# A change to a kernel

A Trainium2 kernel in raw Bass. Each change is traced through the code before it is run; then its result is given, and at the end why.

## The inputs

From the reference program:

~~~python
D_MODEL = 1024
BATCH = 1
SEQ = 256
DEPTH = 2
DEC_BATCH = 8
DEC_SEQ = 8
PAST_LEN = 2048
PAGE_SIZE = 128
N_MIXERS = 2
N_LAYERS_A = (DEPTH + 1) // 2
N_LAYERS_B = DEPTH // 2
A_HEADS = 8
A_KEY = 128
A_VAL = D_MODEL // A_HEADS
B_HEADS = 4
B_KEY = D_MODEL // 2 // B_HEADS
B_VAL = D_MODEL // B_HEADS
B_GATE_RANK = 16
B_GATE_NORMALIZER = 16.0
CHUNK = 16
MEM_LEN = 256
X_HEADS = 4
X_HEAD_DIM = D_MODEL // X_HEADS
N_EXPERTS = 16
N_GROUPS = 4
EXPERTS_PER_GROUP = N_EXPERTS // N_GROUPS
TOP_K = 2
D_EXPERT = 512
DN_ALPHA = (2 * DEPTH) ** 0.25
DN_BETA = (8 * DEPTH) ** -0.25
LN_EPS = 1e-5
RMS_EPS = 1e-6
A_IN = 2 * A_HEADS * A_KEY + A_HEADS * A_VAL + D_MODEL
B_IN = 2 * B_HEADS * B_KEY + B_HEADS * B_VAL + D_MODEL + B_GATE_RANK
kernel_name = "hgrn2_gla_memxattn_grouped_moe_step"
F32 = jnp.float32
_drawn_inputs = setup_inputs
def setup_inputs(seed: int = 0) -> dict:
    key = jax.random.key(seed)
    ks = iter(jax.random.split(key, 32))
    def nrm(shape, scale):
        return jax.random.normal(next(ks), shape, F32) * scale
    D = D_MODEL
    return {
        "x_prompt": nrm((BATCH, SEQ, D), 1.0),
        "x_sample": nrm((DEC_BATCH, DEC_SEQ, D), 1.0),
        "state_hgrn": nrm((N_LAYERS_A, DEC_BATCH, A_HEADS, A_KEY, A_VAL), 0.5),
        "state_gla": nrm((N_LAYERS_B, DEC_BATCH, B_HEADS, B_KEY, B_VAL), 1.0),
        "cache_mem_k": nrm((DEPTH, DEC_BATCH, MEM_LEN, X_HEADS, X_HEAD_DIM), 1.0),
        "cache_mem_v": nrm((DEPTH, DEC_BATCH, MEM_LEN, X_HEADS, X_HEAD_DIM), 1.0),
        "mem_prompt": nrm((BATCH, MEM_LEN, D), 1.0),
        "hgrn_w_in": nrm((N_LAYERS_A, D, A_IN), D ** -0.5),
        "hgrn_lb_logits": nrm((DEPTH + 1, A_HEADS * A_KEY), 0.1),
        "hgrn_norm_g": 1.0 + nrm((N_LAYERS_A, A_VAL), 0.02),
        "hgrn_w_out": nrm((N_LAYERS_A, A_HEADS * A_VAL, D), DN_BETA * (A_HEADS * A_VAL) ** -0.5),
        "gla_w_in": nrm((N_LAYERS_B, D, B_IN), D ** -0.5),
        "gla_w_gk2": nrm((N_LAYERS_B, B_GATE_RANK, B_HEADS * B_KEY), B_GATE_RANK ** -0.5),
        "gla_b_gk2": nrm((N_LAYERS_B, B_HEADS * B_KEY), 0.02),
        "gla_norm_g": 1.0 + nrm((N_LAYERS_B, B_VAL), 0.02),
        "gla_w_out": nrm((N_LAYERS_B, B_HEADS * B_VAL, D), DN_BETA * (B_HEADS * B_VAL) ** -0.5),
        "xattn_w_q": nrm((DEPTH, D, D), D ** -0.5),
        "xattn_w_kv": nrm((DEPTH, D, 2 * D), D ** -0.5),
        "xattn_w_o": nrm((DEPTH, D, D), DN_BETA * D ** -0.5),
        "router_w": nrm((D, N_EXPERTS), D ** -0.5),
        "router_bias": nrm((N_EXPERTS,), 0.01),
        "moe_w_gate": nrm((DEPTH, N_EXPERTS, D, D_EXPERT), D ** -0.5),
        "moe_w_up": nrm((DEPTH, N_EXPERTS, D, D_EXPERT), D ** -0.5),
        "moe_w_down": nrm((DEPTH, N_EXPERTS, D_EXPERT, D), DN_BETA * D_EXPERT ** -0.5),
        "ln_g": 1.0 + nrm((DEPTH, 3, D), 0.02),
        "ln_b": nrm((DEPTH, 3, D), 0.02),
    }
def setup_inputs(seed=0):
    import zlib
    import numpy as np
    out = dict(_drawn_inputs(seed))
    spreads = {}
    factors = {'hgrn_norm_g': 3.232, 'gla_b_gk2': 6.455, 'gla_norm_g': 8.0}
    for name, (base, spread) in spreads.items():
        noise = np.random.default_rng([zlib.crc32(name.encode()), seed]).standard_normal(out[name].shape)
        drawn = base * np.exp(spread * noise) if base else spread * noise
        out[name] = __import__('jax').numpy.asarray(drawn.astype(out[name].dtype))
    for name, factor in factors.items():
        out[name] = (out[name] * factor).astype(out[name].dtype)
    return out
~~~

## The kernel

This version passes the check below. Parts that the changes do not touch are left out, as marked.

~~~python
from contextlib import ExitStack
import concourse.bass as bass
from concourse import mybir
F32 = mybir.dt.float32
F32R = mybir.dt.float32r
I32 = mybir.dt.int32
U32 = mybir.dt.uint32
ACT = mybir.ActivationFunctionType
ALU = mybir.AluOpType
AX_X = mybir.AxisListType.X
P = 128
D = 1024
KT = D // P
LAYERS = 2
PROMPT = 256
SAMPLES, SAMPLE_T = 8, 8
NT = PROMPT + SAMPLES * SAMPLE_T
# ... lines 18 to 24 left out
ALPHA = (2 * LAYERS) ** 0.25
# ... lines 26 to 28 left out
NR, NH = 4, 3
NB = 512
GCH = 24
KV_BLOCKS = (6, 2)
IN_BLOCKS = (8, 6)
BLOCKS0 = KV_BLOCKS[0] + IN_BLOCKS[0] + 6
BLOCKS1 = BLOCKS0 + KV_BLOCKS[1] + IN_BLOCKS[1] + 6
MOE_ORDER = []
for _e in range(EPG):
    MOE_ORDER += [("gate", _e, 0), ("gate", _e, 1), ("up", _e, 0), ("up", _e, 1)]
    if _e:
        MOE_ORDER += [("down", _e - 1, 0), ("down", _e - 1, 1)]
MOE_ORDER += [("down", EPG - 1, 0), ("down", EPG - 1, 1)]
# ... lines 42 to 49 stand in the diff
    return KV_BLOCKS[0] if l == 0 else BLOCKS0 + KV_BLOCKS[1]
def kv_outs(l):
    return 16 * (KV_BLOCKS[0] + l * KV_BLOCKS[1]) // 2
def block_kind(l, n):
# ... lines 54 to 60 left out
CHUNKS0 = 2 * BLOCKS0 + KV_CHUNKS
CHUNKS1 = 2 * BLOCKS1 + 2 * KV_CHUNKS
def chunk_no(db):
    k = 2 * db
    for l in range(LAYERS):
        if db >= first_block(l) + IN_BLOCKS[l] + 4:
            k += KV_CHUNKS
    return k
def keys_no(l):
    return chunk_no(first_block(l) + IN_BLOCKS[l] + 3) + 2
def in_end(l):
    return chunk_no(first_block(l) + IN_BLOCKS[l])
# ... lines 73 to 78 left out
def split_limit(db):
    l = 0 if db < BLOCKS0 else 1
    if db < first_block(l) + IN_BLOCKS[l]:
# ... lines 82 to 84 left out
def slot_of(k):
    return (k - CHUNKS0) % NR if k < CHUNKS0 else (k - CHUNKS1) % NR
# ... lines 87 to 92 left out
def moe_loads_of(l, j):
    r = j % MR
    return (dense_loads(r, CHUNKS0 if l == 0 else CHUNKS1) if r < NR else 0) + j // MR + 1
# ... lines 96 to 98 left out
def side_start(i):
    return 4 if isinstance(i, int) and i == 0 else i * SIDES + 5
# ... lines 101 to 104 left out
def side_order(first, last):
    out = [(1 if first else -1, "cw", 0)]
    for j, (what, n) in sorted(SIDE.items()):
        if (what == "own" and not first) or (what in ("ix", "t") and last):
# ... lines 109 to 111 left out
def x_rows(db):
    n = KT // len(X_AFTER)
    return range(X_AFTER.index(db) * n, X_AFTER.index(db) * n + n) if db in X_AFTER else ()
# ... lines 115 to 130 left out
def decoder_step(nc, a):
    with ExitStack() as ctx:
# ... lines 133 to 136 left out
        with nc.sbuf_tensor("raw", [P, NR, 4, NB], F32) as raw:
            pass
        w_lo = sb("w_lo", [P, NR, 4, NB], F32R)
# ... lines 140 to 150 left out
        before = sb("before", [P, P])
# ... lines 152 to 185 left out
        ps = ctx.enter_context(nc.psum_tensor("ps", [P, 8, 512], F32))
# ... lines 187 to 194 left out
        for l in range(LAYERS):
            H, V, VB, _ = mixer_shape(l)
            own = {"q": ([P, H, NT], F32), "k": ([P, H, NT], F32), "b": ([P, H, NT], F32), "e": ([P, 4, H, NT], F32),
# ... lines 198 to 226 left out
        st_moe = stage("moe", {
# ... lines 228 to 254 left out
        x_go = sem("x_go")
# ... lines 256 to 311 left out
        def block_source(db):
            if db < KV_BLOCKS[0]:
                return a["xattn_w_kv"][db // 4], (db % 4) * NB
            l = 0 if db < BLOCKS0 else 1
            if db < first_block(l):
                return a["xattn_w_kv"][1], (4 + db - first_block(1)) * NB
            n = db - first_block(l)
# ... lines 319 to 327 left out
        def _(sp):
            def load(k, groups, src, dst=None):
                l = 0 if k < CHUNKS0 else 1
                n = k - NR - keys_no(l)
                if k >= CHUNKS0 and k - CHUNKS0 < NR:
# ... lines 333 to 335 left out
                elif k >= NR:
                    sp.wait_ge(w_used, at(k - NR + 1, groups, GCH))
# ... lines 338 to 346 left out
            def dense(first, last, groups):
                for k in range(first, last):
                    l = 0 if k < CHUNKS0 else 1
                    n = k - keys_no(l)
                    if 0 <= n < KV_CHUNKS:
                        kind, n = ("k", n) if n < BATCHES else ("v", n - BATCHES + NH)
                        load(k, groups, memory(l, kind, n), raw[:, slot_of(k)].rearrange("p (t u) c -> p t u c", u=2))
                        if (kind, n) == ("k", 3):
                            values(l, 0)
                        elif (kind, n) == ("k", BATCHES - 1):
                            values(l, 1)
                            values(l, 2)
                        elif (kind, n) == ("v", 4):
                            sp.wait_ge(at_sc, 4 * l + 3)
                            values(l, 5)
                    else:
                        k2 = k - l * KV_CHUNKS - (KV_CHUNKS if n >= KV_CHUNKS else 0)
                        w, col = block_source(k2 // 2)
                        load(k, groups, chunk_of(w, col, k2 % 2))
                        if n == KV_CHUNKS + 1:
                            sp.wait_ge(at_sc, 4 * l + 4)
                            for n in range(6, BATCHES):
                                values(l, n)
            def group(l, base, groups, g, first):
                order = [4, 5, 6, 7, 0, 1, 2, 3] + list(range(MR, GCH)) if first else range(GCH)
                for j in order:
# ... lines 373 to 375 left out
                    if isinstance(g, int):
# ... lines 377 to 380 left out
                    if first and NR <= j < MR:
                        sp.wait_ge(at_ol, 4 * (l + 1))
                    elif first and j < NR:
                        sp.wait_ge(w_used, at(base - NR + j + 1, groups, GCH))
# ... lines 385 to 398 left out
            dense(3, 2 * KV_BLOCKS[0], None)
# ... lines 400 to 402 left out
            done = 2 * KV_BLOCKS[0]
            for l in range(LAYERS):
                H, V, VB, _ = mixer_shape(l)
# ... lines 406 to 414 left out
                        sp.wait_ge(hd_qp, 2)
                    sp.dma_start(m["states"][h % 3], s_in[:, h].rearrange("b k v -> k b v")).then_inc(s0_in[h % 3], 16)
                if l == 1:
                    for part in range(2):
# ... lines 419 to 429 stand in the diff
                state_in(1)
                dense(in_end(l), in_end(l) + NR, groups)
                state_in(2)
                done = in_end(l) + NR
# ... lines 434 to 442 left out
                dense(done, last, groups)
                done = last
                group(l, last, 0 if groups is None else groups, 0, True)
                sp.wait_ge(rt_n, l + 1)
                nl = sp.value_load(n_last[0:1, 0:1], min_val=3, max_val=11)
                with sp.Fori(1, nl) as i:
                    group(l, last, i if groups is None else groups + i, i % GROUPS, False)
                group(l, last, nl if groups is None else groups + nl, GROUPS - 1, False)
                groups = nl + 1 if groups is None else groups + nl + 1
            sp.wait_ge(mo[1]["out"], nl * 16 + 16)
# ... lines 453 to 460 left out
        def _(pool):
# ... lines 462 to 471 left out
            nc.gpsimd.sem_inc(ident_made, 1)
# ... lines 473 to 517 left out
            nc.gpsimd.sem_inc(consts, 1)
            def kv_store(db):
                par = db % 2
                l, c = divmod(db if db < KV_BLOCKS[0] else 4 + 4 + db - first_block(1), 4)
                pool.wait_ge(evac[par], db // 2 + 1)
                dst = a["mem_k_prompt" if c < 2 else "mem_v_prompt"][l, 0].rearrange("(t p) h d -> p t (h d)", p=P)
                pool.dma_start(dst[:, :, (c % 2) * NB:(c % 2 + 1) * NB], kv_staged(db)).then_inc(kv_out[par], 16)
            for db in range(KV_BLOCKS[0]):
                kv_store(db)
            def load_ln(q):
                if q == 3:
                    pool.wait_ge(mo[0]["z"], nl * 3 + 5)
                    nc.gpsimd.sem_inc(x_go, 1)
# ... lines 531 to 534 left out
            def tables(l):
# ... lines 536 to 557 left out
                nc.gpsimd.sem_inc(hd_tab, 1)
# ... lines 559 to 597 left out
            def head_mask(l, h):
                n = 8 * l + h
                pool.wait_ge(hd_kl, n + 1)
                if h:
                    pool.wait_ge(hd_us, us_done(l, h))
                    pool.wait_ge(hd_carry, min(n + 2, 8 * l + mixer_shape(l)[0]))
                nc.gpsimd.tensor_tensor(masked_keys(l)[0:96], high_low_keys(l)[0:96].bitcast(F32).unsqueeze(2).to_broadcast([96, 2, 4, P]),
# ... lines 605 to 613 stand in the diff
                head_levels(l, 0)
                head_levels(l, 1)
                for nb in range(IN_BLOCKS[l]):
                    if block_kind(l, nb)[0] == "v":
                        db = first_block(l) + nb
# ... lines 619 to 636 left out
                    pool.dma_start(x_rows_out[l][1 + t * P:1 + t * P + live(t), :], x[0:live(t), t, :]).then_inc(ln_in, 16)
                pool.dma_start(x_rows_out[l][0:1, :], x[P - 1:P, 2, :]).then_inc(ln_in, 16)
                pool.wait_ge(ln_in, rows_kept(l))
                load_ln(3 * l + 2)
                s = mo[l]
                def gather(i):
                    pool.wait_ge(s["read"], side_start(i) + (3 if isinstance(i, int) else 2))
                    pool.wait_ge(s["xa"], i + 1)
# ... lines 645 to 661 stand in the diff
        def _(act):
            splits = [0]
            def split(k, groups):
                r = slot_of(k)
# ... lines 666 to 675 left out
                nc.scalar.activation(hi_at(hi_slot(k)), raw_at(r), ACT.Copy).then_inc(w_high, 1)
            def split_expert(l, j, g, first):
                base = CHUNKS0 if l == 0 else CHUNKS1
                act.wait_ge(loaded[j % MR], at(16 * moe_loads_of(l, j), g, 16 * GCH // MR))
                act.wait_ge(w_used, at(base if first and j < MH else base + j - MH + 1, g, GCH))
                nc.scalar.activation(hi_at(j % MH), raw_at(j % MR), ACT.Copy).then_inc(w_high, 1)
            def split_next(n, g):
# ... lines 683 to 685 left out
                nc.scalar.activation(hi_at(hi_slot(k)), raw_at(slot_of(k)), ACT.Copy).then_inc(w_high, 1)
# ... lines 687 to 694 left out
            def transposed(u, hi, tiles, kts):
                for kt in kts:
                    act.wait_ge(xt_ps, 8 * u + kt + 1)
                    nc.scalar.activation(hi[:, kt, 0:tiles * P], ps[:, turn_bank(u, kt), 0:tiles * P], ACT.Copy).then_inc(xt_h, 1)
            def tile_rstd(q, t):
# ... lines 700 to 703 left out
                nc.scalar.activation(rs, rs, ACT.Exp, scale=-0.5).then_inc(ln_rstd, 1)
            def turned(u, t):
                n = live(t)
                per = NB // n
                for half in range(KT // per):
                    act.wait_ge(xt_ps, turns(u, t) + half + 1)
                    nc.scalar.activation(xt_hi[:, per * half:per * (half + 1), t * P:t * P + n],
                                         ps[:, turn_bank0(u, t) + half, :].rearrange("p (k s) -> p k s", s=n), ACT.Copy).then_inc(xt_h, 1)
            def layer_norm(q, u, moe=False):
                def rows_hi(t):
                    act.wait_ge(ln_done, norms(q) + t + 1)
                    nc.scalar.activation(st_moe["xn_hi"][:, t, :], x[:, t, :], ACT.Copy).then_inc(mo[q // 3]["xh"], 1)
# ... lines 716 to 728 left out
            def gate_exps(l, c):
# ... lines 730 to 734 left out
                nc.scalar.activation(e[:, 1, hs, :], e[:, 0, hs, :], ACT.Exp, scale=-gs)
                nc.scalar.activation(e[:, 3, hs, :], e[:, 3, hs, :], ACT.Exp, scale=gs)
                nc.scalar.activation(e[:, 2, hs, :], b, ACT.Exp, scale=gs)
                nc.scalar.activation(e[:, 0, hs, :], e[:, 0, hs, :], ACT.Exp, scale=gs)
                nc.scalar.activation(m["dc"][:, hs, 0:NCH], b[:, :, CH - 1:PROMPT:CH], ACT.Exp, scale=gs)
                nc.scalar.activation(m["dc"][:, hs, NCH:NCH + 8], b[:, :, PROMPT + 7:NT:8], ACT.Exp, scale=gs).then_inc(hd_e, 1)
            def head_keys(l, h):
                m, n = st_mix[l], l * 8 + h
                act.wait_ge(hd_tr, n + 1)
                nc.scalar.activation(m["kt"][:, n % 2], ps[:, 2, 0:PROMPT], ACT.Copy).then_inc(hd_kt, 1)
                if h:
                    act.wait_ge(hd_km, n)
                nc.scalar.activation(high_low_keys(l)[0:96], ps[0:96, 2, PROMPT:2 * PROMPT].rearrange("p (f k) -> p f k", f=2), ACT.Copy).then_inc(hd_kh, 1)
            def head_rows(l, h):
                V, m, n = mixer_shape(l)[1], st_mix[l], l * 8 + h
                act.wait_ge(hd_in, n + 1)
                nc.scalar.activation(m["os"][:, 0], ps[:, 5, 0:2 * V], ACT.Copy).then_inc(hd_os, 1)
            def head_mid(l, h):
# ... lines 753 to 756 left out
                nc.scalar.activation(m["st"][:, n % 2, 0:V], ps[:, 3, 0:V], ACT.Copy).then_inc(hd_mid, 1)
# ... lines 758 to 765 left out
            def head_norm(l, h):
# ... lines 767 to 771 left out
                nc.scalar.activation(m["rn"][:], ps[:, 4, 0:NT], ACT.Ln, bias=eps[:, 0:1], scale=1.0 / V).then_inc(hd_ln, 1)
                act.wait_ge(hd_ln, n + 1)
                nc.scalar.activation(m["rn"][:], m["rn"][:], ACT.Exp, scale=-0.5).then_inc(hd_r, 1)
                act.wait_ge(hd_y, n + 1)
                nc.scalar.activation(xt_hi[:, h * VB:(h + 1) * VB, 0:NT], m["y"][:], ACT.Copy).then_inc(hd_hi, 1)
            nc.scalar.preload_act_table_set("natural_log_exp_and_others")
            def memory_rows(t, half):
                act.wait_ge(xt_ps, 4 * t + 2 * half + 2)
                nc.scalar.activation(st_kv["mem_hi"][:, 4 * half:4 * half + 4, t * P:(t + 1) * P], ps[:, 4 + 2 * t + half, :].rearrange("p (k s) -> p k s", s=P),
                                     ACT.Copy).then_inc(xt_h, 2)
            def first_piece(kc):
                act.wait_ge(first_in[kc] if kc < 3 else loaded[slot_of(0)], 16)
                nc.scalar.activation(hi_at(hi_slot(0))[:, kc, :], raw_at(slot_of(0))[:, kc, :], ACT.Copy).then_inc(first_high if kc < 3 else w_high, 1)
# ... lines 785 to 793 left out
            for db in range(KV_BLOCKS[0]):
# ... lines 795 to 797 left out
                block_out(db, None, kv_staged(db), ps[:, 4 * par:4 * par + 2, :], ACT.Copy).then_inc(evac[par], 1)
# ... lines 799 to 801 left out
            nc.scalar.activation(r_hi[:], router[:], ACT.Copy).then_inc(rt_w, 1)
# ... lines 803 to 805 left out
            for l in range(LAYERS):
# ... lines 807 to 812 left out
                def decay_args():
                    act.wait_ge(mx_lr, 1)
                    nc.scalar.activation(m["lr_t"], ps[0:16, 7, 0:NT], ACT.Copy).then_inc(mx_lrc, 1)
# ... lines 816 to 818 left out
                def decay_logs():
                    act.wait_ge(mx_lrc, 5)
                    nc.scalar.activation(m["b"][:], m["b"][:], ACT.Exp, scale=-1.0).then_inc(mx_lrc, 1)
                    act.wait_ge(mx_lrc, 6)
                    nc.scalar.activation(m["b"][:], m["b"][:], ACT.Ln, bias=1.0).then_inc(mx_ln, 1)
                for nb in range(IN_BLOCKS[l]):
# ... lines 825 to 834 left out
                    elif kind == "v":
# ... lines 836 to 842 left out
                        nc.scalar.activation(m["v"][64:P, 2, c * NB:(c + 1) * NB], ps[0:64, 4 * par + 2, :], ACT.Copy).then_inc(v_high, 1)
# ... lines 844 to 851 left out
                    else:
                        if kind == "q":
                            gate_exps(1, 0)
                        block_out(db, groups, m[kind][:], four, ACT.Copy,
                                  scale=float(P) ** -0.5 if kind == "q" else 1.0).then_inc(evac[par], 1)
# ... lines 857 to 866 left out
                db = first_block(l) + IN_BLOCKS[l]
# ... lines 868 to 874 left out
                for c in range(2):
                    d2 = db + 2 + c
                    b4 = 4 * (d2 % 2)
                    block_out(d2, groups, t_["q"][:, 4 * c:4 * c + 4, :], ps[:, b4:b4 + 4, 0:PROMPT], ACT.Copy)
                    nc.scalar.activation(t_["qs"][:, 4 * c:4 * c + 4, :, 0:8], ps[:, b4:b4 + 4, PROMPT:NT].rearrange("p c (b i) -> p c b i", b=8),
                                         ACT.Copy).then_inc(evac[d2 % 2], 1)
                def keys_out(n):
                    for s in (0, 2):
# ... lines 883 to 885 left out
                        nc.scalar.activation(t_["kt"][:, n % KT_SLOTS, 2 * s:2 * s + 2, :], ps[:, key_bank(n, s), :].rearrange("p (b m) -> p b m", b=2),
                                             ACT.Copy).then_inc(at_ka, 1)
                def exps(t, banks):
                    act.wait_ge(at_max, 4 * l + t + 1)
                    s = ps[:, banks:banks + 2, :].rearrange("p a (b m) -> p (a b) m", b=2)
                    for hh in range(XH):
                        ins = nc.scalar.activation(t_["p"][:, t, hh, :], s[:, hh, :], ACT.Exp,
                                                   bias=t_["mx"][:, t, hh:hh + 1], scale=float(D // XH) ** -0.5,
                                                   accum_out=t_["sum"][:, t, hh:hh + 1])
                    ins.then_inc(at_exp, 1)
                def prompt_pt(r):
                    act.wait_ge(at_pt, 8 * l + r + 1)
                    nc.scalar.activation(t_["pt"][:, r % 2, :, (r // 2) * P:(r // 2 + 1) * P],
                                         ps[:, (0, 1, 6, 7)[r], :].rearrange("p (h q) -> p h q", h=XH), ACT.Copy).then_inc(at_pta, 1)
                def samples_pt(r):
                    act.wait_ge(at_pt, 8 * l + 4 + 2 * r + 1)
                    nc.scalar.activation(t_["pts"][:, r, 0], ps[:, 6 - 2 * r, :].rearrange("p (h s) -> p h s", h=XH), ACT.Copy).then_inc(at_pta, 1)
                def rows_out(r):
# ... lines 904 to 907 left out
                    nc.scalar.activation(t_["rows"][:, r, 0:NB], ps[:, 6 - 2 * r, :], ACT.Copy).then_inc(at_ona, 1)
                def rows_back(r):
                    act.wait_ge(at_ot, 2 * l + r + 1)
                    nc.scalar.activation(xt_hi[:, :, PROMPT + 32 * r:PROMPT + 32 * r + 32].rearrange("p k (b i) -> p k b i", b=4),
                                         ps[:, 2 + 4 * r:4 + 4 * r, :].rearrange("p a (k b i) -> p (a k) b i", k=4, b=4)[:, :, :, 0:8],
                                         ACT.Copy).then_inc(at_oh, 1)
# ... lines 914 to 928 left out
                for c in range(2):
                    act.wait_ge(at_pv, 2 * l + c + 1)
                    nc.scalar.activation(xt_hi[:, 4 * c:4 * c + 4, 0:PROMPT], ps[:, 2 - 2 * c:4 - 2 * c, :].rearrange("p a (b q) -> p (a b) q", b=2),
                                         ACT.Copy).then_inc(at_oh, 1)
# ... lines 933 to 945 left out
                m, s = st_moe, mo[l]
# ... lines 947 to 950 left out
                nc.scalar.activation(m["rt"][:], ps[0:EXPERTS, 4, 0:TILES * P], ACT.Copy).then_inc(rt_c, 1)
                act.wait_ge(rt_ps, 2 * l + 2)
                nc.scalar.activation(m["sc"][:].rearrange("p t e -> p (t e)"), ps[:, 5, 0:TILES * EXPERTS], ACT.Exp, scale=-1.0).then_inc(rt_e, 1)
                for j in range(2, MH):
                    split_expert(l, j, g0, True)
                def side(i, what, n, k, bank_no=7):
                    if what in ("own", "ix"):
# ... lines 958 to 960 left out
                    if what == "cw":
                        nc.scalar.activation(m["cw"][:], bank[:, 0:EPG], ACT.Copy).then_inc(s["read"], 1)
                    elif what == "g":
                        nc.scalar.activation(m["xg"][:, n * NB:(n + 1) * NB], bank, ACT.Copy).then_inc(s["read"], 1)
                    else:
                        nc.scalar.activation(xt_hi[:, 4 * n:4 * n + 4, 0:P], bank.rearrange("p (k s) -> p k s", k=4), ACT.Copy).then_inc(s["xgh"], 1)
                def row_sums(i):
                    act.wait_ge(s["z"], i * 3)
                    nc.scalar.activation(m["aside"][:], x[:, 0, :], ACT.Copy, scale=-1.0 / D, accum_out=mean_var[:, 0, 0:1]).then_inc(s["zs"], 1)
                    act.wait_ge(s["zs"], i * 4)
                    nc.scalar.activation(m["aside"][:], x[:, 0, :], ACT.Square, bias=mean_var[:, 0, 0:1], accum_out=mean_var[:, 0, 1:2]).then_inc(s["zs"], 1)
                def row_rstd(i):
                    act.wait_ge(s["zs"], i * 4 + 1)
# ... lines 974 to 986 stand in the diff
                            if j == GU_LAST[e]:
                                act.wait_ge(w_used, at(base + j + 1, g, GCH))
                                act.wait_ge(s["h"], i * EPG + e + 1)
                                nc.scalar.activation(m["sil"][:], ps[:, 2 * (e % 2), :], ACT.Silu).then_inc(s["sil"], 1)
                        if j in T_AFTER:
                            e = T_AFTER[j]
                            act.wait_ge(s["t"], i * EPG + e + 1)
                            nc.scalar.activation(m["ht_hi"][:, e % 2], ps[:, 6, :].rearrange("p (k s) -> p k s", k=4), ACT.Copy).then_inc(s["hth"], 1)
# ... lines 995 to 1007 stand in the diff
                    side(0, what, n, k + 1, bank)
                base = CHUNKS0 if l == 0 else CHUNKS1
                visit(0, True, False)
                act.wait_ge(rt_n, l + 1)
                nl = act.value_load(n_last[0:1, 0:1], min_val=3, max_val=11)
                with act.Fori(1, nl) as i:
                    visit(i, False, False)
                visit(nl, False, True)
                groups = nl + 1 if groups is None else groups + nl + 1
                nc.scalar.preload_act_table_set("natural_log_exp_and_others")
                row_sums(nl + 1)
                row_rstd(nl + 1)
                def kv_block_out(db):
                    par = db % 2
                    block_out(db, groups, kv_staged(db), ps[:, 4 * par:4 * par + 2, :], ACT.Copy).then_inc(evac[par], 1)
                if l == 0:
# ... lines 1024 to 1026 left out
                    kv_block_out(BLOCKS0)
# ... lines 1028 to 1032 left out
                    kv_block_out(BLOCKS0 + 1)
        @block.vector
        def _(dve):
# ... lines 1036 to 1062 left out
            def add_tile(db, t, c):
                n = live(t)
                cols = x[0:n, t, c * NB:(c + 1) * NB]
                ins = nc.vector.scalar_tensor_tensor(out=cols, in0=cols, scalar=ALPHA, in1=ps[0:n, 4 * (db % 2) + t, :],
                                                     op0=ALU.mult, op1=ALU.add)
                if t == 2:
                    link(ins)
                    ins = nc.vector.tensor_tensor(cols, cols, ps[64:P, 4 * (db % 2) + t, :], ALU.add)
# ... lines 1071 to 1087 left out
            def tile_norm(q, t):
                n = live(t)
                link(nc.vector.bn_aggr(mean_var[0:n, t, :], stats[0:n, t, :]))
                nc.vector.tensor_scalar(rstd[0:n, t:t + 1], mean_var[0:n, t, 1:2], LN_EPS, None, ALU.add).then_inc(ln_var, 1)
# ... lines 1092 to 1096 left out
                nc.vector.scalar_tensor_tensor(out=xt, in0=xt, scalar=rstd[0:n, t:t + 1], in1=ln_gb[0:n, 1, :],
                                               op0=ALU.mult, op1=ALU.add).then_inc(ln_done, 1)
# ... lines 1099 to 1169 left out
            for l in range(LAYERS):
# ... lines 1171 to 1176 left out
                def scan(hh):
                    nc.vector.tensor_tensor_scan(m["b"][:, hh, :], carry[:], m["b"][:, hh, :], 0.0, ALU.mult, ALU.add).then_inc(mx_scan, 1)
# ... lines 1179 to 1209 left out
                for nb in range(IN_BLOCKS[l]):
# ... lines 1211 to 1226 left out
                    elif l == 1 and kind == "gate" and c == 0:
                        dve.wait_ge(evac[0], first_block(1) // 2 + 2)
                        dve.wait_ge(evac[1], first_block(1) // 2 + 2)
# ... lines 1230 to 1232 left out
                    if kind == "f":
# ... lines 1234 to 1239 left out
                        nc.vector.tensor_scalar(m["k"][:, hs, :], m["b"][:, hs, :], -1.0, 1.0, ALU.mult, ALU.add).then_inc(mx_fg, 1)
                    if kind == "v":
                        dve.wait_ge(v_high, 2 * l + c + 1)
                        cols = m["v"][64:P, 2, c * NB:(c + 1) * NB]
                        nc.vector.tensor_tensor(cols, cols, ps[64:P, 4 * par + 2, :], ALU.add).then_inc(evac[par], 1)
# ... lines 1245 to 1283 left out
                def head_squares(h):
                    dve.wait_ge(hd_sq, 8 * l + h + 1)
                    nc.vector.tensor_tensor(m["sq"][:, 0], m["sq"][:, 0], m["sq"][:, 1], ALU.add).then_inc(hd_sa, 1)
# ... lines 1287 to 1296 left out
                def head_end(h):
# ... lines 1298 to 1302 left out
                    nc.vector.scalar_tensor_tensor(out=st[:, V:2 * V], in0=st[:, 0:V], scalar=m["d128"][:, h, 1:2],
                                                   in1=ps[:, 3, V:2 * V], op0=ALU.mult, op1=ALU.add).then_inc(hd_end, 1)
# ... lines 1305 to 1431 left out
                m, s = st_moe, mo[l]
# ... lines 1433 to 1441 left out
                link(V_.tensor_tensor(m["sel"][:], m["sc"][:], r_bias[:].unsqueeze(1).to_broadcast([P, TILES, EXPERTS]), ALU.add))
                sel = m["sel"][:].rearrange("p t (g e) -> p t g e", g=GROUPS)
                V_.tensor_tensor(m["pair"][:, :, :, 0:3], sel[:, :, :, 0:3], sel[:, :, :, 1:4], ALU.add)
                V_.tensor_tensor(m["pair"][:, :, :, 3:5], sel[:, :, :, 0:2], sel[:, :, :, 2:4], ALU.add)
                link(V_.tensor_tensor(m["pair"][:, :, :, 5:6], sel[:, :, :, 0:1], sel[:, :, :, 3:4], ALU.add))
# ... lines 1447 to 1460 left out
                link(V_.tensor_scalar(m["r1"][:], m["r1"][:], BIG, -BIG, ALU.mult, ALU.add))
                link(V_.tensor_tensor(m["sel"][:], m["sel"][:], m["r1"][:], ALU.add))
# ... lines 1463 to 1465 left out
                link(V_.tensor_tensor(m["p2"][:], m["pos"][:], m["p2"][:], ALU.add))
                link(V_.tensor_scalar(m["pos"][:], m["pos"][:], 256.0, 384.0, ALU.is_ge, ALU.mult))
                link(V_.tensor_tensor(m["p2"][:], m["p2"][:], m["pos"][:], ALU.add))
                link(V_.tensor_tensor(m["p2"][:], m["p2"][:], g_base[:].unsqueeze(1).to_broadcast([P, TILES, GROUPS]), ALU.add))
                link(V_.tensor_tensor(m["p2"][:], m["p2"][:], m["g"][:], ALU.mult))
                link(V_.tensor_reduce(u_slot[:], m["p2"][:], AX_X, ALU.add))
                link(V_.tensor_scalar(u_slot[:], u_slot[:], -1.0, None, ALU.add))
# ... lines 1473 to 1478 left out
                link(V_.tensor_tensor(m["mc"][:], m["mc"][:], m["mc2"][:], ALU.add))
                link(V_.tensor_scalar(m["mc"][:], m["mc"][:], float(GROUPS - 1), None, ALU.add))
# ... lines 1481 to 1485 left out
                V_.tensor_scalar(u_slot[:], u_slot[:], -float(P), None, ALU.add).then_inc(s["p"], 1)
                def side(i, what, n, k, bank_no=7):
                    bank = ps[:, bank_no, :]
                    if what == "own":
                        dve.wait_ge(s["side"], k)
                        V_.tensor_copy(row_ix[:], bank[:, 0:1]).then_inc(s["read"], 1)
                    elif what == "ix":
                        dve.wait_ge(s["side"], k)
                        V_.tensor_copy(row_ix[:], bank[:, 0:1]).then_inc(s["read"], 1)
                    elif what == "t":
                        dve.wait_ge(s["xgh"], 2 * i + n + 3)
                        V_.tensor_tensor(xt_lo[:, 4 * n:4 * n + 4, 0:P], bank.rearrange("p (k s) -> p k s", k=4),
                                         xt_hi[:, 4 * n:4 * n + 4, 0:P].bitcast(F32), ALU.subtract).then_inc(s["read"], 1)
                def rows_taken(i):
                    if not isinstance(i, int):
                        dve.wait_ge(s["out"], i * 16)
                    V_.tensor_copy(row_out[:], row_ix[:])
                def next_pick(i, first):
                    dve.wait_ge(s["side"], side_start(i) + (2 if first else 1))
                    dve.wait_ge(s["p"], i * 2 + 2)
                    for t in range(TILES):
                        ins = V_.tensor_scalar(m["pick"][:, t, :], slot_no[:], u_slot[:, t:t + 1], None, ALU.is_equal)
                    ins.then_inc(s["p"], 1)
                    dve.wait_ge(s["p"], i * 2 + 3)
                    V_.tensor_scalar(u_slot[:], u_slot[:], -float(P), None, ALU.add).then_inc(s["p"], 1)
# ... lines 1511 to 1518 stand in the diff
                                            op0=ALU.add, op1=ALU.mult).then_inc(s["z"], 1)
                def row_norm(i):
                    dve.wait_ge(s["zs"], i * 4 + 3)
                    dve.wait_ge(s["z"], i * 3 + 1)
                    V_.scalar_tensor_tensor(out=x[:, 1, :], in0=x[:, 1, :], scalar=rstd[:, 0:1], in1=ln_gb[:, 1, :],
                                            op0=ALU.mult, op1=ALU.add).then_inc(s["z"], 1)
                def visit(i, first, last_one):
                    g = i if groups is None else groups + i
                    if not first:
                        row_sum(i, g)
                    uses = side_order(first, last_one)
                    for j in range(GCH):
# ... lines 1531 to 1540 left out
                        for k, (jj, what, n) in enumerate(uses):
                            if max(jj, 0) == j:
                                side(i, what, n, side_start(i) + k + 1)
                        if j == PICK_AFTER:
                            rows_taken(i)
                            if not last_one:
                                next_pick(i, first)
                        if j + MH < GCH or not last_one:
# ... lines 1549 to 1556 stand in the diff
                link(V_.tensor_reduce(m["gm"][:], m["sel"][:], AX_X, ALU.max))
                first_of(m["r2"][:], m["sel"][:], m["gm"][:], e_rank[:], EXPERTS)
                link(V_.tensor_scalar(m["r1"][:], m["r2"][:], -2 * BIG, None, ALU.mult))
                link(V_.tensor_tensor(m["sel"][:], m["sel"][:], m["r1"][:], ALU.add))
                link(V_.tensor_reduce(m["gm"][:], m["sel"][:], AX_X, ALU.max))
                first_of(m["r3"][:], m["sel"][:], m["gm"][:], e_rank[:], EXPERTS)
                link(V_.tensor_tensor(m["r2"][:], m["r2"][:], m["r3"][:], ALU.add))
                link(V_.tensor_tensor(m["r2"][:], m["r2"][:], m["sc"][:], ALU.mult))
                link(V_.tensor_reduce(m["gm"][:], m["r2"][:], AX_X, ALU.add))
                link(V_.reciprocal(m["gm"][:], m["gm"][:]))
                link(V_.tensor_tensor(m["r2"][:], m["r2"][:], m["gm"][:].unsqueeze(2).to_broadcast([P, TILES, EXPERTS]), ALU.mult))
                for t in range(TILES):
                    ins = V_.tensor_reduce(comb4[:, t, :], m["r2"][:, t, :].rearrange("p (g e) -> p e g", g=GROUPS), AX_X, ALU.add)
# ... lines 1570 to 1575 left out
                nl = dve.value_load(n_last[0:1, 0:1], min_val=3, max_val=11)
                with dve.Fori(1, nl) as i:
                    visit(i, False, False)
                visit(nl, False, True)
                groups = nl + 1 if groups is None else groups + nl + 1
                row_sum(nl + 1, groups)
                row_gain(nl + 1)
                row_norm(nl + 1)
                if l == 0:
# ... lines 1585 to 1587 left out
                    split_ahead(BLOCKS0, groups)
# ... lines 1589 to 1595 left out
                    split_ahead(BLOCKS0 + 1, groups)
        @block.tensor
        def _(pe):
# ... lines 1599 to 1622 left out
            def memory_chunk(db, groups, half, first, last):
                k = chunk_no(db) + half
                if first == 0:
                    pe.wait_ge(w_low, at(k + 1, groups, GCH))
                for kc in range(first, last):
# ... lines 1628 to 1630 left out
            def dense(db, groups, mode, tiles=TILES):
                par = db % 2
                if db >= 2:
                    pe.wait_ge(evac[par], db // 2)
                for half in range(2):
                    k = chunk_no(db) + half
                    if k == 0:
                        pe.wait_ge(xt_l, 6)
                    else:
                        pe.wait_ge(w_low, at(k + 1, groups, GCH))
                    if k == 1:
                        pe.wait_ge(xt_l, 8)
                    r, rh = slot_of(k), hi_slot(k)
                    for kc in range(4):
                        kt = 4 * half + kc
                        if k == 0:
                            pe.wait_ge(first_low if kc < 3 else w_low, kc + 1 if kc < 3 else 1)
                        start, stop = kt == 0, kt == KT - 1
                        if db < KV_BLOCKS[0]:
                            ins = memory_products(db, r, rh, kc, kt)
                        elif mode == "T":
                            for n in range(4):
                                cols = slice(n * P, (n + 1) * P)
                                ins = three(ps[:, 4 * par + n, 0:NT], w_hi[:, rh, kc, cols], w_lo[:, r, kc, cols],
                                            xt_hi[:, kt, 0:NT], xt_lo[:, kt, 0:NT], start, stop, True)
                        else:
                            for t in range(tiles):
                                ins = tile_products(par, r, rh, kc, kt, t)
                    ins.then_inc(w_used, 1)
# ... lines 1660 to 1767 left out
            def head_inter(l, h):
# ... lines 1769 to 1772 left out
                else:
                    pe.wait_ge(evac[1], (first_block(l) + IN_BLOCKS[l]) // 2)
# ... lines 1775 to 1779 left out
            def head_output(l, h):
                H, V, VB, _ = mixer_shape(l)
# ... lines 1782 to 1821 left out
            def head_mean(l, h):
                H, V, VB, _ = mixer_shape(l)
# ... lines 1824 to 1852 left out
            for l in range(LAYERS):
                H, V, VB, _ = mixer_shape(l)
# ... lines 1855 to 2056 left out
                def side(i, what, n, k, bank_no=7):
                    if bank_no == 7:
                        pe.wait_ge(s["read"], k - 1)
                    elif what == "t":
                        pe.wait_ge(s["read"], n + 1)
# ... lines 2062 to 2080 left out
                            ins = nc.tensor.transpose(ps[:, bank_no, kc * P:(kc + 1) * P], m["xg"][:, n * NB + kc:(n + 1) * NB:4], ident[:])
                    ins.then_inc(s["side"], 1)
                def visit(i, first, last_one):
# ... lines 2084 to 2087 left out
                    for j, (what, e, half) in enumerate(MOE_ORDER):
# ... lines 2089 to 2097 left out
                        if first and j < 2:
                            pe.wait_ge(s["read"], 3 + j)
# ... lines 2100 to 2126 left out
                nl = pe.value_load(n_last[0:1, 0:1], min_val=3, max_val=11)
# ... lines 2128 to 2182 left out
~~~

## The check

Each version is built for the chip and then run in the instruction-level simulator with its race detector on. The run must end, and the outputs must be finite and agree with the reference within bounds. A version can fail by a data race, a semaphore race, a deadlock, NaN or inf, wrong values, a read of memory that it has not written, or a refusal by the build. The simulator fills memory that was never written with NaN and refuses most reads of bytes that still belong to an earlier tile.

## Change 1, to the kernel above

~~~diff
--- before.py
+++ after.py
@@ -42,8 +42,9 @@
 GU_LAST = [MOE_ORDER.index(("up", e, 1)) for e in range(EPG)]
 T_AFTER = {GU_LAST[1] - 2: 0, GU_LAST[1] + 4: 1, GU_LAST[2] + 4: 2, GU_LAST[3] + 1: 3}
 MR, MH = 8, 4
-SIDE = {5: ("own", 0), 14: ("ix", 0), 20: ("t", 0), 21: ("t", 1)}
-PICK_AFTER = 12
+SIDE = {5: ("own", 0), 15: ("ix", 0), 20: ("t", 0), 21: ("t", 1)}
+PICK_AFTER = 14
+NORM_AFTER = (8, 10)
 def mixer_shape(l):
     return (8, 128, 1, 1.0) if l == 0 else (4, 256, 2, 1.0 / GATE_NORM)
 def first_block(l):
@@ -419,11 +420,11 @@
                         sp.wait_ge(mem_in[part], 32)
                         sp.dma_start(late_mem[part].bitcast(F32), mem_rows_kept[part]).then_inc(mem_in[part], 16)
                 if l == 1:
-                    dense(done, done + NR, groups)
+                    dense(done, done + NR + 2, groups)
                     sp.wait_ge(mo[0]["out"], groups * 16)
                     for t in range(TILES):
                         sp.dma_start(x[0:live(t), t, :], x_next[0][1 + t * P:1 + t * P + live(t), :]).then_inc(x_in, 16)
-                    done += NR
+                    done += NR + 2
                 dense(done, in_end(l), groups)
                 sp.wait_ge(mx_scan, 8 * l + H)
                 state_in(0)
@@ -605,9 +606,11 @@
                                         mask4[0:96].unsqueeze(1).unsqueeze(3).to_broadcast([96, 2, 4, P]), ALU.mult).then_inc(hd_km, 1)
             for l in range(LAYERS):
                 H, V, VB, _ = mixer_shape(l)
+                if l:
+                    kv_store(BLOCKS0)
                 load_ln(3 * l)
-                for db in range(BLOCKS0, first_block(l)):
-                    kv_store(db)
+                if l:
+                    kv_store(BLOCKS0 + 1)
                 tables(l)
                 pool.wait_ge(hd_kp, (0, 2, 3)[l + 1])
                 pool.wait_ge(hd_qp, (0, 2, 3)[l + 1])
@@ -645,17 +648,28 @@
                     nc.gpsimd.sem_inc(x_go, 1)
                     nc.gpsimd.indirect_dma_start(st_moe["xg"][:], None, x_rows_out[l][:, :],
                                                  bass.IndirectOffsetOnAxis(ap=row_ix[:, 0:1], axis=0)).then_inc(s["xg_in"], 16)
+                def keep_rows(i):
+                    if isinstance(i, int):
+                        pool.wait_ge(s["read"], 2)
+                    else:
+                        pool.wait_ge(s["read"], side_start(i))
+                        pool.wait_ge(s["z"], i * 3)
+                    nc.gpsimd.sem_inc(x_go, 1)
+                    nc.gpsimd.tensor_copy(st_moe["xa"][:], st_moe["xg"][:]).then_inc(s["xa"], 1)
                 def scatter(i):
                     pool.wait_ge(s["z"], i * 3 + 2)
                     nc.gpsimd.sem_inc(x_go, 1)
                     nc.gpsimd.indirect_dma_start(x_next[l][:, :], bass.IndirectOffsetOnAxis(ap=row_out[:, 0:1], axis=0),
                                                  x[:, 1, :], None).then_inc(s["out"], 16)
+                keep_rows(0)
                 gather(0)
                 pool.wait_ge(rt_n, l + 1)
                 nl = pool.value_load(n_last[0:1, 0:1], min_val=3, max_val=11)
                 with pool.Fori(1, nl) as i:
+                    keep_rows(i)
                     scatter(i)
                     gather(i)
+                keep_rows(nl)
                 scatter(nl)
                 scatter(nl + 1)
         @block.scalar
@@ -974,13 +988,8 @@
                     nc.scalar.activation(rstd[:, 0:1], mean_var[:, 0, 1:2], ACT.Ln, bias=ln_eps[:, 0:1], scale=1.0 / D).then_inc(s["zs"], 1)
                     act.wait_ge(s["zs"], i * 4 + 2)
                     nc.scalar.activation(rstd[:, 0:1], rstd[:, 0:1], ACT.Exp, scale=-0.5).then_inc(s["zs"], 1)
-                def own_rows_scaled():
-                    nc.scalar.activation(m["xa"][:], m["xg"][:], ACT.Copy, scale=ALPHA).then_inc(s["xa"], 1)
                 def visit(i, first, last_one):
                     g = i if groups is None else groups + i
-                    if not first:
-                        row_sums(i)
-                        own_rows_scaled()
                     uses = side_order(first, last_one)
                     for j in range(GCH):
                         for e in range(EPG):
@@ -995,13 +1004,14 @@
                         for k, (jj, what, n) in enumerate(uses):
                             if max(jj, 0) == j:
                                 side(i, what, n, side_start(i) + k + 1)
-                        if first and j == 2:
-                            own_rows_scaled()
                         if j + MH < GCH or not last_one:
                             split_expert(l, j + MH, g, False)
                         elif l == 0 and j + MH - GCH < NH:
                             split_next(j + MH - GCH, g)
-                        if not first and j == 0:
+                        if not first and j == 1:
+                            row_sums(i)
+                        if not first and j == 8:
+                            nc.scalar.preload_act_table_set("natural_log_exp_and_others")
                             row_rstd(i)
                             nc.scalar.preload_act_table_set("silu_and_others")
                 for k, (what, n, bank) in enumerate((("g", 0, 7), ("g", 1, 6), ("t", 0, 2), ("t", 1, 3))):
@@ -1511,8 +1521,8 @@
                 def row_sum(i, g):
                     dve.wait_ge(w_used, at(base, g, GCH))
                     dve.wait_ge(s["xa"], i)
-                    V_.tensor_tensor(x[:, 0, :].rearrange("p (a c) -> p a c", a=2), ps[:, 4:6, :],
-                                     m["xa"][:].rearrange("p (a c) -> p a c", a=2), ALU.add).then_inc(s["z"], 1)
+                    V_.scalar_tensor_tensor(out=x[:, 0, :].rearrange("p (a c) -> p a c", a=2), in0=m["xa"][:].rearrange("p (a c) -> p a c", a=2),
+                                            scalar=ALPHA, in1=ps[:, 4:6, :], op0=ALU.mult, op1=ALU.add).then_inc(s["z"], 1)
                 def row_gain(i):
                     dve.wait_ge(s["zs"], i * 4)
                     V_.scalar_tensor_tensor(out=x[:, 1, :], in0=x[:, 0, :], scalar=mean_var[:, 0, 0:1], in1=ln_gb[:, 0, :],
@@ -1549,8 +1559,8 @@
                             split_expert(base + j + MH, j + MH, g)
                         elif l == 0 and j + MH - GCH < NH:
                             split_next(j + MH - GCH, g)
-                        if not first and j < 2:
-                            (row_gain, row_norm)[j](i)
+                        if not first and j in NORM_AFTER:
+                            (row_gain, row_norm)[NORM_AFTER.index(j)](i)
                 split_expert(base + 1, 1, g0)
                 for n in range(2):
                     side(-1, "t", n, 3 + n, 2 + n)
~~~

### Trace

1. Hunks in order.
- Constants: `ix` moves from chunk 14 to 15, `PICK_AFTER` from 12 to 14, new `NORM_AFTER = (8, 10)`.
- SP, layer 1: `NR + 2` = 6 chunks are loaded before the wait on `mo[0]["out"]` and the `x` loads; `done` follows.
- Pool, layer 1: `kv_store(BLOCKS0)` goes ahead of `load_ln(3)`, `kv_store(BLOCKS0 + 1)` stays behind it.
- Pool: new `keep_rows`, copying `xg` to `xa`, incrementing `x_go` and `s["xa"]`; called for 0, each i and nl.
- ACT: `own_rows_scaled` removed; `row_sums` moves to j = 1, `row_rstd` to j = 8 with a table preload.
- DVE: `row_sum` becomes ALPHA * `xa` + banks 4 and 5; `row_gain` and `row_norm` move to j = 8 and 10.

2. Count of `xa`. `keep_rows(0)` gives 1, each loop trip i gives i + 1, `keep_rows(nl)` gives nl + 1. `gather(i)` waits for i + 1, `row_sum(i)` for i, and the tail `row_sum(nl + 1)` for nl + 1. With nl = 3 the copies are 0, 1, 2, 3, so the last wait for 4 is met.

3. Is `xg` complete when `keep_rows(0)` reads it? ACT writes its halves in the two "g" sides, each incrementing `read`. Could a "t" read supply the second increment? PE's t0 may start at `read` 1, but DVE's t0 waits `xgh` ≥ 2·(-1)+0+3 = 1, which ACT raises only in its t0, queued after g1. ACT is strict FIFO, so `read` ≥ 2 means g0 and g1.

4. Is `xg` complete for trip i? `keep_rows(i)` waits `read` ≥ `side_start(i)`. From `side_start(0)` = 4, visit 0 adds cw, own, ix, t, t and reaches 9 = `side_start(1)` if `SIDES` is 4, which fits i*SIDES+5. The t transposes of visit i-1 cover all columns of the gathered `xg`, and PE's wait on `xg_in` puts their reads after its arrival. The PE line waiting on `xg_in` is left out; the removed ACT copy had no wait of its own on `xg_in` either, and the same chain through t serves here. PE waits `read` ≥ k - 1 per side, so the count cannot run ahead.

5. Overwrites. `xa` for trip i is written after `z` ≥ 3i. The tail wait `nl*3+5` with three increments per trip gives a start of 2, so `row_sum(i)` makes exactly 3i: the old `xa` has been read. `xg` is overwritten by `gather(i)` only after `xa` ≥ i + 1, the Pool copy's own completion. The Trainium skill's GPSIMD reference says that a Pool instruction's completion gates what waits on its semaphore and does not hold back the next Pool instruction.

6. Does the first copy land on bytes in use? It now runs right after g1, while DVE still computes `r2`, `r3`, `gm`; formerly it ran at ACT's j = 2. The layout of `st_moe` is left out. PE's g products are complete by then. An overlap of `xa` with routing scratch would race, and no printed line shows one. This stays a residual risk.

7. `row_sum` operands: `xa` and the output in SBUF, one tensor input in PSUM. The Trainium skill's PSUM page permits one PSUM tensor input per VectorE instruction. Shapes are [P, 2, 512] throughout, and ALPHA moves from the copy into the sum, so the value is alike. All start at partition 0. The Pool copy touches SBUF only.

8. Norm chain in visit i. ACT at j = 1: Copy makes `zs` 4i, Square 4i+1. At j = 8 Ln makes 4i+2, Exp 4i+3. DVE at j = 8 waits 4i, at j = 10 waits 4i+3. Can ACT fail to reach j = 8? Its split of chunk 12 needs `w_used` base+9, that is PE through chunk 8. DVE does its chunks up to 7 and its own split of 12 without waiting for the norm, and `row_sum(i)`, freeing banks 4 and 5, still stands first. No cycle. `x[:, 0, :]` is rewritten only by the next `row_sum`, after `row_norm` saw Square and Exp complete.

9. Scatter against `rows_taken`. With i = 1: `row_norm` at j = 10 makes `z` = 5, `scatter(1)` waits for 5, then `out` reaches 16, which `rows_taken(1)` at j = 14 needs. The norm precedes the pick in DVE's order, so this is safe; the reverse would have hung. `row_gain(2)` writes `x[:, 1, :]` after `rows_taken(1)` saw scatter 1 complete. At nl the same holds, with the tail after it.

10. Pick and index. DVE at 14 copies `row_ix` to `row_out`, then picks; `ix` at 15 overwrites `row_ix`. `next_pick(0)` waits `side` ≥ 6, met by cw and own at chunks 1 and 5. The gather issued after 15 feeds t at 20; Pool needs `keep_rows(i)` and then `scatter(i)` from j = 10 first. Nothing closes a loop.

11. Tables: Copy and Square at j = 1 run with the silu set as they did before. Ln and Exp have their set preloaded at j = 8, and silu is restored before `GU_LAST[2]` = 13. `GU_LAST[1]` = 7 lies before it.

12. SP. `BLOCKS0` = 20. Chunks `CHUNKS0` + 4 and + 5 wait for `w_used` of chunks + 0 and + 1, both halves of block 20. Does block 20 need the new `x`? Its source is `xattn_w_kv[1]` and its operand is the memory, whose late load SP issues earlier in its stream. If PE turned a tile of `x` before finishing block 20, SP would hang. PE's tail is left out, but ACT prints `kv_block_out(BLOCKS0)` ahead of five unseen lines and then block 21, and DVE similarly has `split_ahead(BLOCKS0)` first. Nothing printed puts `x` before block 20. Slots: + 4 reuses the slot of + 0, guarded by that wait. `done` rises by 6, so no chunk is loaded twice.

13. Pool's `kv_store(BLOCKS0)` waits `evac[0]` ≥ 11; even blocks 0 to 20 give 11. Does that evacuation need `load_ln(3)`? The gain and bias serve a later layer norm. `scatter(nl + 1)` is already issued, so SP's `out` wait of `groups * 16` is met independently. `load_ln(3)` still waits for `z` = 3nl+5 before touching `ln_gb`.

14. `x_go` gains increments; no printed line waits on it, and its uses stand beside Pool's waits. A waiter in left-out lines cannot be ruled out, though a count dependent on nl would be awkward.

15. Weighing: every printed count and order closes. The riskiest new access is Pool's read of `xg` and write of `xa`, closed by `pool.wait_ge(s["read"], side_start(i))` and `pool.wait_ge(s["z"], i * 3)`. Residual doubts are PE's unseen order around block 20 (a hang) and the unseen place of `xa` (a race). The forecast is that the version should pass.

Verdict before the run: it passes the check (chance of passing: 77 in 100).

### Result

The version passed the check. It also gave the right result on a Trainium2 chip.

## Why change 1 passed

A near version failed with a data race:

~~~text
RaceCondition: Single-core race (core 0)
WRITE(moe_xg) without proper synchronization with prior op READ(moe_xg) which is Pool instruction #145, but this WRITE is only synchronized with Pool instructions through #136. The current op is SDMA packets on SWDGE queue 0 (qPoolDynamic) engines 0,1,2,3,4,5,6,7,8,9,10,11,12,13,14,15 (#26 on engine 0).
Prior Instruction I-1340 :  PL TensorCopy out=[dt.float32@moe_xa_set:[[1024, 128], [1, 1024]]] in=[dt.float32@moe_xg_set:[[1024, 128], [1, 1024]]]  update:S[mo0_xa]++1
[cut]
~~~

From that version to this one:

~~~diff
--- before.py
+++ after.py
@@ -645,4 +645,5 @@
                 def gather(i):
                     pool.wait_ge(s["read"], side_start(i) + (3 if isinstance(i, int) else 2))
+                    pool.wait_ge(s["xa"], i + 1)
                     nc.gpsimd.sem_inc(x_go, 1)
                     nc.gpsimd.indirect_dma_start(st_moe["xg"][:], None, x_rows_out[l][:, :],
~~~

The change moves the copy of `st_moe["xg"]` into `st_moe["xa"]` from ACT to Pool. `gather` overwrites `st_moe["xg"]` soon after, also from Pool's queue. The easiest break is to take that shared queue as an order.

The passing version keeps `pool.wait_ge(s["xa"], i + 1)` in `gather`. `keep_rows(0)` raises `s["xa"]` to 1 and `keep_rows(i)` raises it to i + 1, each on completion of the `tensor_copy`. The DMA is therefore issued only after the Pool copy has finished reading `xg`.

The near version differs by that line alone. Its remaining wait, `s["read"]`, counts side results and says nothing of the Pool copy. `nc.gpsimd.sem_inc(x_go, 1)` does not close the gap either. The message names the pair: WRITE(moe_xg) by SWDGE packets against I-1340, a Pool TensorCopy from `moe_xg` to `moe_xa`, Pool #145, with the write synchronized only through #136. It is likely the first copy and gather; the message does not give the trip.

The deciding rule comes from the message: a DMA issued from Pool is not ordered behind an earlier Pool compute instruction unless a wait or an explicit drain covers that instruction. The GPSIMD page agrees that an instruction's completion gates only what waits on its semaphore. The line already stood in the kernel before the change, where it guarded against ACT's copy.

The trace in hindsight. The forecast was right. Step 5 decided it: "`xg` is overwritten by `gather(i)` only after `xa` ≥ i + 1, the Pool copy's own completion". Step 15 ranks other waits as the riskiest, but step 5 closes the risk that the near version shows. Recounted: with nl = 3, `xa` ends at 4; side starts are 4 and 9; `z` starts at 2 and is 5 after `row_norm(1)`; `zs` runs from 4i to 4i + 3; `evac[0]` is 11. Step 6 (place of `xa`), step 12 (PE's order around block 20), step 4 (PE's `xg_in` wait) and step 14 (`x_go` waiters) rested on left-out lines. The pass settles steps 6 and 12 for the checker's inputs, and the chip run gave the right result."}

To carry over. When a copy moves onto the Pool engine and a Pool-issued DMA later overwrites the copy's source, check that a wait or an explicit drain on Pool covers the copy before the DMA is issued, a wait with the count for that trip.
